# A change to a kernel

A Trainium2 kernel in Tile for eight cores. Each change is traced through the code before it is run; then its result is given, and at the end why.

## The inputs

From the reference program:

~~~python
D_MODEL = 1024
BATCH = 1
SEQ = 1024
DEPTH = 1
MLSTM_HEADS = 4
MLSTM_HEAD_DIM = 256
MLSTM_WIDTH = MLSTM_HEADS * MLSTM_HEAD_DIM
CONV_WIDTH = 4
CHUNK = 64
POOL_WINDOWS = (2, 4, 8, 16)
POOL_GROUPS = len(POOL_WINDOWS)
POOL_GROUP_DIM = 128
POOL_WIDTH = POOL_GROUPS * POOL_GROUP_DIM
N_BRANCHES = 2
D_FF = int(math.ceil((8 * D_MODEL / 3) / 256) * 256)
EPS = 1e-6
SPLIT_SIZES = (2 * MLSTM_WIDTH, MLSTM_WIDTH, MLSTM_WIDTH, MLSTM_HEADS, MLSTM_HEADS, POOL_WIDTH, N_BRANCHES * D_MODEL)
N_IN = sum(SPLIT_SIZES)
kernel_name = "hybrid_mlstm_pool_gated_block"
_drawn_inputs = setup_float32
def setup_float32(seed: int = 0) -> dict:
    key = jax.random.key(0)
    ks = jax.random.split(key, 20)
    nrm = lambda k, shape, scale: jax.random.normal(k, shape, jnp.float32) * scale
    return {
        "x": nrm(ks[0], (BATCH, SEQ, D_MODEL), 1.0),
        "norm1_g": 1.0 + nrm(ks[1], (DEPTH, D_MODEL), 0.02),
        "w_in": nrm(ks[2], (DEPTH, D_MODEL, N_IN), D_MODEL ** -0.5),
        "conv_qk": nrm(ks[3], (DEPTH, CONV_WIDTH, 2 * MLSTM_WIDTH), CONV_WIDTH ** -0.5),
        "b_igate": nrm(ks[4], (DEPTH, MLSTM_HEADS), 0.1),
        "b_fgate": jnp.tile(jnp.linspace(3.0, 6.0, MLSTM_HEADS, dtype=jnp.float32)[None], (DEPTH, 1))
                   + nrm(ks[5], (DEPTH, MLSTM_HEADS), 0.1),
        "mh_norm_g": 1.0 + nrm(ks[6], (DEPTH, MLSTM_WIDTH), 0.02),
        "w_pool": nrm(ks[7], (DEPTH, POOL_GROUPS, POOL_GROUP_DIM, POOL_GROUP_DIM), POOL_GROUP_DIM ** -0.5),
        "pool_scale": 1.0 + nrm(ks[8], (DEPTH, POOL_WIDTH), 0.1),
        "w_branch_a": nrm(ks[9], (DEPTH, MLSTM_WIDTH, D_MODEL), MLSTM_WIDTH ** -0.5),
        "w_branch_b": nrm(ks[10], (DEPTH, POOL_WIDTH, D_MODEL), POOL_WIDTH ** -0.5),
        "b_gate": nrm(ks[11], (DEPTH, N_BRANCHES * D_MODEL), 0.01),
        "w_out": nrm(ks[12], (DEPTH, D_MODEL, D_MODEL), D_MODEL ** -0.5),
        "norm2_g": 1.0 + nrm(ks[13], (DEPTH, D_MODEL), 0.02),
        "w_ffn_gate": nrm(ks[14], (DEPTH, D_MODEL, D_FF), D_MODEL ** -0.5),
        "w_ffn_up": nrm(ks[15], (DEPTH, D_MODEL, D_FF), D_MODEL ** -0.5),
        "w_ffn_down": nrm(ks[16], (DEPTH, D_FF, D_MODEL), D_FF ** -0.5),
        "final_norm_g": 1.0 + nrm(ks[17], (D_MODEL,), 0.02),
    }
def setup_float32(seed=0):
    import zlib
    import numpy as np
    out = dict(_drawn_inputs(seed))
    spreads = {}
    factors = {'norm1_g': 3.864,
     'b_igate': 64.0,
     'mh_norm_g': 8.0,
     'b_gate': 21.437,
     'norm2_g': 4.108,
     'final_norm_g': 8.251}
    for name, (base, spread) in spreads.items():
        noise = np.random.default_rng([zlib.crc32(name.encode()), seed]).standard_normal(out[name].shape)
        drawn = base * np.exp(spread * noise) if base else spread * noise
        out[name] = __import__('jax').numpy.asarray(drawn.astype(out[name].dtype))
    for name, factor in factors.items():
        out[name] = (out[name] * factor).astype(out[name].dtype)
    return out
def setup_inputs():
    return {k: jnp.asarray(v).astype(jnp.bfloat16) for k, v in setup_float32(0).items()}
~~~

## The kernel

This version passes the check below.

~~~python
import numpy as np
from concourse import bass, mybir
from concourse.libnrt import (
    TRN2_NUM_CORES_PER_NODE,
    PhysicalAddress,
    get_dma_mask_from_physical,
    logical_to_physical_core_id,
)
from concourse.kernels.custom_comms.operand import DstId, remote_transfer
NODE = TRN2_NUM_CORES_PER_NODE
BF = mybir.dt.bfloat16
F32 = mybir.dt.float32
I32 = mybir.dt.int32
ALU = mybir.AluOpType
ACT = mybir.ActivationFunctionType
ET = mybir.EngineType
EPS = 1e-6
NEG = -1.0e30
LN64 = float(np.log(64.0))
FH = 1408
FC = [(0, 512), (512, 512), (1024, 384)]
def input_shard_spec():
    return {
        "b_igate": (None, ("core_a", "core_b")),
        "b_fgate": (None, ("core_a", "core_b")),
        "mh_norm_g": (None, ("core_a", "core_b")),
        "w_ffn_gate": (None, None, "hbm"),
        "w_ffn_up": (None, None, "hbm"),
        "w_ffn_down": (None, "hbm", None),
    }
def phys_by_rank(arm):
    base = arm.logical - arm.logical % 8
    return [
        logical_to_physical_core_id(base + r, arm.node_id_4, trn_type="TRN2")
        for r in range(8)
    ]
def split_mask(mask, n):
    eng = [e for e in range(16) if mask >> e & 1]
    out, at = [], 0
    for i in range(n):
        k = (len(eng) - at) // (n - i)
        out.append(sum(1 << e for e in eng[at : at + k]))
        at += k
    return out
def pair_send(tc, cc, sem, moves):
    for arm in tc.SwitchCoreId([ET.Pool]):
        rank = arm.logical % 8
        to = phys_by_rank(arm)[rank ^ 1]
        pa = PhysicalAddress.from_phys(to)
        masks = split_mask(get_dma_mask_from_physical(arm.pa.phys, to), len(moves))
        cc.remote_dma_fused(
            [
                remote_transfer(
                    dst_ids=[DstId(rid=pa.rid, pnc=pa.pnc)],
                    dma_engine_mask=m,
                    remote_sem=sem.sem,
                    src=s,
                    dst=d,
                )
                for m, (s, d) in zip(masks, moves)
            ]
        )
    return 16
def rsqrt16(eng, tmp, out, x):
    n = x.shape[-1]
    y, w, y1 = tmp[:, 0:n], tmp[:, n : 2 * n], tmp[:, 2 * n : 3 * n]
    eng.tensor_scalar(y.bitcast(I32), x.bitcast(I32), -0.5, 1597463007.0, ALU.mult, ALU.add)
    for seed, c, dst in ((y, -3.0, y1), (y1, -12.0, out)):
        eng.tensor_tensor(w, seed, x, ALU.mult)
        eng.tensor_tensor(w, w, seed, ALU.mult)
        eng.scalar_tensor_tensor(dst, w, c, seed, ALU.add, ALU.mult)
def kernel(tc, ins, outs):
    nc = tc.nc
    out = outs[0]
    V, S, G, T, SP = nc.vector, nc.scalar, nc.gpsimd, nc.tensor, nc.sync
    x_d = ins["x"][0]
    w_in = ins["w_in"][0]
    with (
        tc.sbuf_pool(name="w", bufs=1) as wp,
        tc.sbuf_pool(name="a", bufs=1) as ap,
        tc.sbuf_pool(name="b", bufs=2) as bp,
        tc.psum_pool(name="pm", bufs=4) as pm,
        tc.psum_pool(name="pt", bufs=2) as pt,
        tc.psum_pool(name="ps", bufs=2) as ps,
    ):
        pid_v = V.partition_id()
        half_v = V.snap(pid_v % 2, min_val=0, max_val=1)
        oth_v = V.snap(1 - half_v, min_val=0, max_val=1)
        head_v = V.snap(pid_v // 2, min_val=0, max_val=3)
        pid_s = SP.partition_id()
        pid_g = G.partition_id()
        half_g = G.snap(pid_g % 2, min_val=0, max_val=1)
        xt = ap.tile([128, 8, 1024], BF, name="xt", tag="xt")
        wq = wp.tile([128, 8, 128], BF, name="wq", tag="q1")
        wk = wp.tile([128, 8, 128], BF, name="wk", tag="q2")
        wv = wp.tile([128, 8, 136], BF, name="wv", tag="q3")
        wo = wp.tile([128, 8, 2, 128], BF, name="wo", tag="q4")
        wgt = [wp.tile([128, 8, 512], BF, name=f"wgt{c}", tag=f"g{c}") for c in range(4)]
        wpi = wp.tile([128, 8, 512], BF, name="wpi", tag="g4")
        wpl = wp.tile([128, 4, 128], BF, name="wpl")
        wb = wp.tile([128, 4, 1024], BF, name="wb", tag="g5")
        def kview(ap_):
            return ap_.rearrange("(k p) c -> p k c", p=128)
        for b in range(4):
            SP.dma_start(out=xt[:, b, :], in_=x_d[b * 128 : (b + 1) * 128, :])
        SP.dma_start(out=wq[:], in_=kview(w_in[:, bass.ds(pid_s * 128, 128)]))
        SP.dma_start(out=wk[:], in_=kview(w_in[:, bass.ds(pid_s * 128 + 1024, 128)]))
        for b in range(4, 8):
            SP.dma_start(out=xt[:, b, :], in_=x_d[b * 128 : (b + 1) * 128, :])
        SP.dma_start(out=wv[:, :, 0:128], in_=kview(w_in[:, bass.ds(pid_s * 128 + 2048, 128)]))
        SP.dma_start(out=wv[:, :, 128:136], in_=kview(w_in[:, 4096:4104]))
        oth_s = SP.snap(pid_s + 1 - 2 * (pid_s % 2), min_val=0, max_val=7)
        SP.dma_start(out=wo[:, :, 0, :], in_=kview(w_in[:, bass.ds(pid_s * 128 + 3072, 128)]))
        SP.dma_start(out=wo[:, :, 1, :], in_=kview(w_in[:, bass.ds(oth_s * 128 + 3072, 128)]))
        gates = kview(w_in[:, 4616:6664])
        for c in range(4):
            SP.dma_start(out=wgt[c][:], in_=gates[:, :, c * 512 : (c + 1) * 512])
        SP.dma_start(out=wpi[:], in_=kview(w_in[:, 4104:4616]))
        SP.dma_start(out=wpl[:], in_=ins["w_pool"][0].rearrange("g c d -> c g d"))
        SP.dma_start(out=wb[:], in_=kview(ins["w_branch_b"][0]))
        n1g = ap.tile([128, 8], BF, name="n1g")
        G.dma_start(out=n1g[:], in_=ins["norm1_g"][0].rearrange("(k p) -> p k", p=128))
        cwq = ap.tile([128, 4], BF, name="cwq")
        cwk = ap.tile([128, 4], BF, name="cwk")
        cq = ins["conv_qk"][0]
        G.dma_start(out=cwq[:], in_=cq[:, bass.ds(pid_g * 128, 128)].rearrange("j p -> p j"))
        G.dma_start(out=cwk[:], in_=cq[:, bass.ds(pid_g * 128 + 1024, 128)].rearrange("j p -> p j"))
        bif = ap.tile([128, 2], BF, name="bif")
        G.dma_start(out=bif[:, 0:1], in_=ins["b_igate"][0:1, :].to_broadcast([128, 1]))
        G.dma_start(out=bif[:, 1:2], in_=ins["b_fgate"][0:1, :].to_broadcast([128, 1]))
        mhg = ap.tile([128, 2], BF, name="mhg")
        mh = ins["mh_norm_g"][0].rearrange("(t p) -> p t", p=128)
        G.dma_start(out=mhg[:, 0:1], in_=mh[:, bass.ds(half_g, 1)])
        G.dma_start(out=mhg[:, 1:2], in_=mh[:, bass.ds(1 - half_g, 1)])
        bgr = ap.tile([1, 2048], BF, name="bgr", tag="t4c")
        G.dma_start(out=bgr[:], in_=ins["b_gate"][0:1, :])
        psc = ap.tile([128, 4], BF, name="psc")
        G.dma_start(out=psc[:], in_=ins["pool_scale"][0].rearrange("(k p) -> p k", p=128))
        n2g = ap.tile([128, 8], BF, name="n2g")
        G.dma_start(out=n2g[:], in_=ins["norm2_g"][0].rearrange("(k p) -> p k", p=128))
        tt = np.arange(1024)
        cnt = np.stack([1.0 / np.minimum(tt + 1, w) for w in (2, 4, 8, 16)]).astype(np.float32)
        cnt = cnt.reshape(4, 8, 128).transpose(1, 0, 2)[:, :, :16].reshape(8, 64).copy()
        cnt_d = nc.inline_tensor(cnt, name="pool_counts")
        rc = ap.tile([128, 4, 128], F32, name="rc", tag="rc")
        for g, w in enumerate((2, 4, 8, 16)):
            G.memset(rc[:, g, :], 1.0 / w)
        G.dma_start(
            out=rc[:, :, 0:16],
            in_=cnt_d[bass.ds(pid_g, 1), :].rearrange("o (g j) -> o g j", g=4).to_broadcast([128, 4, 16]),
        )
        idb = ap.tile([128, 128], BF, name="idb")
        idf = ap.tile([128, 128], F32, name="idf")
        for t in (idb, idf):
            G.memset(t[:], 1.0)
            G.affine_select(out=t[:], in_=t[:], compare_op=ALU.is_equal, fill=0.0, base=0,
                            pattern=[[-1, 128]], channel_multiplier=1)
        caus = ap.tile([128, 128], F32, name="caus")
        G.memset(caus[:], 0.0)
        G.affine_select(out=caus[:], in_=caus[:], compare_op=ALU.is_ge, fill=NEG, base=0,
                        pattern=[[1, 128]], channel_multiplier=-1)
        mask0 = ap.tile([128, 128], F32, name="mask0")
        mask1 = ap.tile([128, 128], F32, name="mask1")
        G.memset(mask0[:, 64:128], 0.0)
        G.memset(mask1[:, 0:64], NEG)
        V.tensor_copy(mask0[:, 0:64], caus[:, bass.ds(half_v * 64, 64)])
        V.tensor_copy(mask1[:, 64:128], caus[:, bass.ds(half_v * 64, 64)])
        stri = ap.tile([8, 8], F32, name="stri")
        G.memset(stri[:], 1.0)
        G.affine_select(out=stri[:], in_=stri[:], compare_op=ALU.is_gt, fill=0.0, base=0,
                        pattern=[[1, 8]], channel_multiplier=-1)
        ohe = ap.tile([8, 2, 4], F32, name="ohe")
        G.memset(ohe[:], 1.0)
        for b in range(2):
            G.affine_select(out=ohe[:, b, :], in_=ohe[:, b, :], compare_op=ALU.is_equal, fill=0.0,
                            base=-b, pattern=[[-2, 4]], channel_multiplier=1)
        one8 = ap.tile([8, 128], F32, name="one8")
        G.memset(one8[:], 1.0)
        oneb = ap.tile([128, 128], BF, name="oneb")
        G.memset(oneb[:], 1.0)
        hT = ap.tile([128, 8, 1040], BF, name="hT", tag="hT")
        G.memset(hT[:, :, 0:16], 0.0)
        ssq = ap.tile([128, 8], F32, name="ssq")
        rstd = ap.tile([128, 8], F32, name="rstd")
        rt = ap.tile([128, 3], F32, name="rt")
        for b in range(8):
            junk = bp.tile([128, 1024], BF, name="junk", tag="w2", bufs=5)
            S.activation(junk[:], xt[:, b, :], ACT.Square, scale=0.5, accum_out=ssq[:, b : b + 1])
            V.tensor_scalar(ssq[:, b : b + 1], ssq[:, b : b + 1], 256 * EPS, None, ALU.add)
            rsqrt16(V, rt, rstd[:, b : b + 1], ssq[:, b : b + 1])
            h = bp.tile([128, 1024], BF, name="h", tag="w2", bufs=5)
            V.tensor_scalar(h[:], xt[:, b, :], rstd[:, b : b + 1], None, ALU.mult)
            tp = pt.tile([128, 8, 128], BF, name="tp")
            for k in range(8):
                T.transpose(tp[:, k, :], h[:, k * 128 : (k + 1) * 128], idb[:])
            V.tensor_tensor(
                hT[:, :, 16 + b * 128 : 16 + (b + 1) * 128], tp[:],
                n1g[:].unsqueeze(2).to_broadcast([128, 8, 128]), ALU.mult)
        xo = ap.tile([128, 1024], BF, name="xo")
        V.tensor_copy(xo[:], xt[:, bass.ds(pid_v, 1), :].rearrange("p o c -> p (o c)"))
        kT = ap.tile([128, 2, 1024], BF, name="kT")
        vin = ap.tile([128, 2, 8, 128], BF, name="vin")
        q2 = ap.tile([128, 2, 512], BF, name="q2")
        hmT = ap.tile([128, 4, 2, 2, 64], BF, name="hmT")
        h2T = vin
        prt = ap.tile([128, 1024], BF, name="prt")
        ev = ap.tile([128, 8, 1024], BF, name="ev", tag="xt")
        with tc.collective(
            replica_groups=[list(range(8))],
            shared_outs=[kT[:], vin[:], q2[:], hmT[:], prt[:], ev[:]],
            sems=5,
        ) as cc:
            zq = ap.tile([128, 1027], BF, name="zq", tag="z0")
            zk = ap.tile([128, 1027], BF, name="zk", tag="z1")
            G.memset(zq[:, 0:3], 0.0)
            G.memset(zk[:, 0:3], 0.0)
            qs = ap.tile([128, 512], BF, name="qs")
            for hf in range(2):
                for z, w in ((zq, wq), (zk, wk)):
                    p = pm.tile([128, 512], F32, name="mm")
                    for k in range(8):
                        T.matmul(p[:], w[:, k, :], hT[:, k, 16 + hf * 512 : 16 + hf * 512 + 512],
                                 start=(k == 0), stop=(k == 7))
                    S.copy(z[:, 3 + hf * 512 : 3 + hf * 512 + 512], p[:])
            zif = ap.tile([128, 8, 8], F32, name="zif")
            for b in range(0, 8, 2):
                p = pm.tile([128, 2, 136], F32, name="mm")
                for e in range(2):
                    for k in range(8):
                        c = 16 + (b + e) * 128
                        T.matmul(p[:, e, :], hT[:, k, c : c + 128], wv[:, k, :], start=(k == 0), stop=(k == 7))
                S.copy(vin[:, 0, b : b + 2, :], p[:, :, 0:128])
                V.tensor_copy(zif[:, b : b + 2, :], p[:, :, 128:136])
            for z, cw, isq in ((zk, cwk, False), (zq, cwq, True)):
                c = ap.tile([128, 1024], F32, name="cv", tag="t4b" if isq else "t4a")
                V.tensor_scalar(c[:], z[:, 3:1027], cw[:, 3:4], None, ALU.mult)
                for j in (2, 1, 0):
                    V.scalar_tensor_tensor(c[:], z[:, j : j + 1024], cw[:, j : j + 1], c[:], ALU.mult, ALU.add)
                th = bp.tile([128, 1024], BF, name="th", tag="w2", bufs=5)
                S.activation(th[:], c[:], ACT.Tanh, scale=0.5)
                if isq:
                    thv = th[:].rearrange("p (b h j) -> p b h j", b=8, h=2)
                    cv_ = c[:].rearrange("p (b h j) -> p b h j", b=8, h=2)
                    for dst, hh in ((qs[:], oth_v), (q2[:, 0, :], half_v)):
                        V.scalar_tensor_tensor(
                            dst.rearrange("p (b j) -> p b j", b=8),
                            thv[:, :, bass.ds(hh, 1), :].rearrange("p b h j -> p b (h j)"), 1.0,
                            cv_[:, :, bass.ds(hh, 1), :].rearrange("p b h j -> p b (h j)"), ALU.add, ALU.mult)
                else:
                    V.scalar_tensor_tensor(kT[:, 0, :], th[:], 1.0, c[:], ALU.add, ALU.mult)
            inc = pair_send(tc, cc, cc.sems[0], [
                (kT[:, 0, :], kT[:, 1, :]),
                (vin[:, 0, :, :].rearrange("p a b -> p (a b)"), vin[:, 1, :, :].rearrange("p a b -> p (a b)")),
                (qs[:], q2[:, 1, :]),
            ])
            cc.wait_inc(cc.sems[0], inc, acquire=[kT[:, 1, :], vin[:, 1], q2[:, 1, :]])
            hTh = wp.tile([128, 8, 8, 64], BF, name="hTh", tag="wa0")
            hv = hT[:, :, 16:1040].rearrange("p k (b h j) -> p k b h j", b=8, h=2)
            for k in range(8):
                V.tensor_copy(hTh[:, k], hv[:, k, :, bass.ds(half_v, 1), :].rearrange("p b h j -> p b (h j)"))
            so = ap.tile([128, 2, 512], BF, name="so", tag="so")
            for dt in range(2):
                p = pm.tile([128, 512], F32, name="mm")
                for k in range(8):
                    T.matmul(p[:], wo[:, k, dt, :], hTh[:, k].rearrange("p b j -> p (b j)"),
                             start=(k == 0), stop=(k == 7))
                S.activation(so[:, dt, :], p[:], ACT.Tanh, scale=0.5)
            mhf = ap.tile([128, 2], F32, name="mhf")
            V.tensor_scalar(mhf[:], mhg[:], 0.5, None, ALU.mult)
            for dt in range(2):
                V.tensor_scalar(so[:, dt, :], so[:, dt, :], 1.0, mhf[:, dt : dt + 1], ALU.add, ALU.mult)
            li = ap.tile([128, 8], F32, name="li")
            ff = ap.tile([128, 8], F32, name="ff")
            bf32 = ap.tile([128, 2], F32, name="bf32")
            V.tensor_copy(bf32[:], bif[:])
            zv = zif[:].rearrange("p b c -> p c b")
            V.tensor_scalar(li[:], zv[:, bass.ds(head_v, 1), :].rearrange("p o b -> p (o b)"),
                            bf32[:, 0:1], None, ALU.add)
            V.tensor_scalar(ff[:], zv[:, bass.ds(head_v + 4, 1), :].rearrange("p o b -> p (o b)"),
                            bf32[:, 1:2], None, ALU.add)
            na = ap.tile([128, 8], F32, name="na")
            V.scalar_tensor_tensor(na[:], ff[:], -1.0, ff[:], ALU.mult, ALU.min)
            S.activation(na[:], na[:], ACT.Exp)
            S.activation(na[:], na[:], ACT.Ln, bias=1.0)
            lf = ap.tile([128, 8], F32, name="lf")
            V.scalar_tensor_tensor(lf[:], ff[:], 0.0, na[:], ALU.min, ALU.subtract)
            p8 = ps.tile([8, 2, 128], F32, name="sm")
            T.transpose(p8[:, 0, :], li[:], idf[:])
            T.transpose(p8[:, 1, :], lf[:], idf[:])
            g8 = ap.tile([8, 4, 128], F32, name="g8")
            V.tensor_tensor_scan(g8[:, 0, :], one8[:], p8[:, 1, :], 0.0, ALU.mult, ALU.add)
            pc = ps.tile([128, 16], F32, name="sm")
            T.matmul(pc[0:8, 0:1], stri[:], g8[:, 0, 127:128], start=True, stop=True)
            B8, G8, M8 = g8[:, 1, :], g8[:, 2, :], g8[:, 3, :]
            V.tensor_scalar(B8, g8[:, 0, :], pc[0:8, 0:1], None, ALU.add)
            V.tensor_tensor(G8, p8[:, 0, :], B8, ALU.subtract)
            V.tensor_tensor_scan(M8, G8, G8, 0.0, ALU.max, ALU.max)
            px = ps.tile([1, 8], F32, name="sm")
            T.transpose(px[:], M8[:, 127:128], idf[0:8, 0:8])
            ex = ap.tile([1, 8], F32, name="ex")
            G.memset(ex[:], 0.0)
            px_s = ap.tile([1, 8], F32, name="px_s")
            V.tensor_copy(px_s[:], px[:])
            V.tensor_tensor_scan(ex[:, 1:8], px_s[:, 0:7], px_s[:, 0:7], 0.0, ALU.max, ALU.max)
            pcm = ps.tile([8, 1], F32, name="sm")
            T.matmul(pcm[:], ex[:], one8[0:1, 0:1], start=True, stop=True)
            V.tensor_scalar(M8, M8, pcm[:], None, ALU.max)
            own = ap.tile([8, 2, 64], F32, name="own")
            V.tensor_scalar(own[:, 0, :], M8[:, bass.ds(half_v * 64, 64)], -1.0, None, ALU.mult)
            V.scalar_tensor_tensor(own[:, 1, :], B8[:, bass.ds(half_v * 64, 64)], -1.0, own[:, 0, :],
                                   ALU.mult, ALU.add)
            S.activation(own[:, 1, :], own[:, 1, :], ACT.Exp)
            pgc = ps.tile([128, 16], F32, name="sm")
            T.transpose(pgc[:, 0:8], G8, idf[0:8, 0:8])
            for b in range(2):
                T.matmul(pgc[b * 64 : b * 64 + 64, 8:12], own[:, 1, :], ohe[:, b, :], start=True, stop=True)
            gcol = ap.tile([128, 8], F32, name="gcol")
            V.tensor_scalar(gcol[:], pgc[:, 0:8], -LN64, None, ALU.add)
            thr = ap.tile([128, 4], F32, name="thr")
            V.tensor_copy(thr[:], pgc[:, 8:12])
            pnm = pm.tile([128, 512], F32, name="mm")
            for b in range(8):
                T.matmul(pnm[:, b * 64 : (b + 1) * 64], idf[0:8, b : b + 1].to_broadcast([8, 128]), own[:, 0, :], start=True, stop=True)
            nm = ap.tile([128, 512], F32, name="nm", tag="nm")
            V.tensor_copy(nm[:], pnm[:])
            nmd = ap.tile([128, 2, 512], F32, name="nmd", tag="t4c")
            for par, mk in ((0, mask0), (1, mask1)):
                V.tensor_tensor(
                    nmd[:, par, :].rearrange("p (i c) -> p i c", i=4),
                    nm[:].rearrange("p (i c) -> p i c", i=4),
                    mk[:].unsqueeze(1).to_broadcast([128, 4, 128]), ALU.add)
            hTo = ap.tile([128, 8, 144], BF, name="hTo")
            V.tensor_copy(hTo[:], hT[:, :, bass.ds(pid_v * 128, 144)])
            gt = ap.tile([128, 2048], BF, name="gt", tag="t4a")
            for c in range(4):
                p = pm.tile([128, 512], F32, name="mm")
                for k in range(8):
                    T.matmul(p[:], hTo[:, k, 16:144], wgt[c][:, k, :], start=(k == 0), stop=False)
                T.matmul(p[:], oneb[0:1, :], bgr[:, c * 512 : (c + 1) * 512], start=False, stop=True)
                S.activation(gt[:, c * 512 : (c + 1) * 512], p[:], ACT.Tanh, scale=0.5)
            pT = ap.tile([128, 4, 144], F32, name="pT")
            for g in range(4):
                p = pm.tile([128, 144], F32, name="mm")
                for k in range(8):
                    T.matmul(p[:], wpi[:, k, g * 128 : (g + 1) * 128], hTo[:, k, :], start=(k == 0), stop=(k == 7))
                S.copy(pT[:, g, :], p[:])
            acc = pT
            for i, st in enumerate((1, 2, 4, 8)):
                nx = ap.tile([128, 4, 144], F32, name=f"pl{i}", tag=f"z{i % 2}")
                V.tensor_copy(nx[:, :, 0:st] if i else nx[:, :, 0:st], acc[:, :, 0:st])
                V.tensor_tensor(nx[:, i:, st:], acc[:, i:, st:], acc[:, i:, : 144 - st], ALU.add)
                if i:
                    V.tensor_copy(nx[:, 0:i, st:], acc[:, 0:i, st:])
                acc = nx
            pd = ap.tile([128, 4, 128], BF, name="pd")
            pw = bp.tile([128, 4, 128], F32, name="pw", tag="w2", bufs=5)
            V.tensor_tensor(pw[:], acc[:, :, 16:], rc[:], ALU.mult)
            V.tensor_tensor(pd[:], pw[:], pT[:, :, 16:], ALU.subtract)
            py = pm.tile([128, 4, 128], F32, name="mm")
            for g in range(4):
                T.matmul(py[:, g, :], wpl[:, g, :], pd[:, g, :], start=True, stop=True)
            yT = ap.tile([128, 4, 128], BF, name="yT")
            V.tensor_tensor(yT[:], py[:], psc[:].unsqueeze(2).to_broadcast([128, 4, 128]), ALU.mult)
            mb = ap.tile([128, 1024], F32, name="mb", tag="t4b")
            for c in range(2):
                p = pm.tile([128, 512], F32, name="mm")
                for g in range(4):
                    T.matmul(p[:], yT[:, g, :], wb[:, g, c * 512 : (c + 1) * 512], start=(g == 0), stop=(g == 3))
                V.scalar_tensor_tensor(mb[:, c * 512 : (c + 1) * 512], gt[:, 1024 + c * 512 : 1536 + c * 512], 1.0,
                                       p[:], ALU.add, ALU.mult)
            wa = [wp.tile([128, 4, 1024], BF, name=f"wa{i}", tag=f"wa{i}") for i in range(2)]
            wou = [wp.tile([128, 4, 1024], BF, name=f"wou{i}", tag=f"wou{i}") for i in range(2)]
            for i in range(2):
                SP.dma_start(out=wa[i][:], in_=kview(ins["w_branch_a"][0])[:, 4 * i : 4 * i + 4])
            for i in range(2):
                SP.dma_start(out=wou[i][:], in_=kview(ins["w_out"][0])[:, 4 * i : 4 * i + 4])
            wf = []
            for i, (c0, cn) in enumerate(FC):
                row = []
                for e, n in enumerate(("w_ffn_gate", "w_ffn_up")):
                    t = wp.tile([128, 8, cn], BF, name=f"wf{e}{i}", tag=f"g{2 * i + e}")
                    SP.dma_start(out=t[:], in_=kview(ins[n][0][:, c0 : c0 + cn]))
                    row.append(t)
                wf.append(row)
            wfd = ap.tile([128, 11, 1024], BF, name="wfd", tag="hT")
            fd = kview(ins["w_ffn_down"][0])
            SP.dma_start(out=wfd[:, 0:6], in_=fd[:, 0:6])
            SP.dma_start(out=wfd[:, 6:11], in_=fd[:, 6:11])
            fng = ap.tile([128, 1024], BF, name="fng", tag="rc")
            SP.dma_start(out=fng[:], in_=ins["final_norm_g"][None, :].to_broadcast([128, 1024]))
            vf = ap.tile([128, 8, 257], BF, name="vf")
            G.memset(vf[:, :, 256:257], 1.0)
            V.tensor_copy(vf[:, :, 0:128], vin[:, 0])
            V.tensor_copy(vf[:, :, 128:256], vin[:, 1])
            snd = wp.tile([128, 8, 2, 64], BF, name="snd", tag="q3")
            P = ap.tile([128, 8, 512], BF, name="P", tag="P")
            st4 = ap.tile([128, 4, 6], F32, name="st4")
            for j in range(8):
                i0 = j // 2
                n = 512 - 128 * i0
                s = pm.tile([128, 512], F32, name="mm")
                for dt in range(2):
                    T.matmul(s[:, 0:n], kT[:, dt, j * 128 : (j + 1) * 128], q2[:, dt, 128 * i0 :],
                             start=(dt == 0), stop=(dt == 1))
                d = bp.tile([128, 512], F32, name="d", tag="w2", bufs=5)
                S.activation(d[:, 0:128], nmd[:, j % 2, 128 * i0 : 128 * i0 + 128], ACT.Exp, bias=gcol[:, j : j + 1])
                if n > 128:
                    S.activation(d[:, 128:n], nm[:, 128 * i0 + 128 :], ACT.Exp, bias=gcol[:, j : j + 1])
                V.tensor_tensor(P[:, j, 128 * i0 :], s[:, 0:n], d[:, 0:n], ALU.mult)
                if j % 2:
                    i = i0
                    o = pm.tile([128, 257], F32, name="mm")
                    for jj in range(2 * i + 2):
                        T.matmul(o[:], P[:, jj, 128 * i : 128 * i + 128], vf[:, jj, :],
                                 start=(jj == 0), stop=(jj == 2 * i + 1))
                    t = st4[:, i, :]
                    V.tensor_scalar(t[:, 0:1], o[:, 256:257], -1.0, thr[:, i : i + 1], ALU.mult, ALU.max)
                    V.tensor_tensor(t[:, 0:1], t[:, 0:1], o[:, 256:257], ALU.max)
                    V.reciprocal(t[:, 1:2], t[:, 0:1])
                    jk = bp.tile([128, 256], F32, name="jk", tag="w2", bufs=5)
                    S.activation(jk[:], o[:, 0:256], ACT.Square, accum_out=t[:, 2:3])
                    V.tensor_scalar(t[:, 3:4], t[:, 2:3], t[:, 1:2], t[:, 1:2], ALU.mult, ALU.mult)
                    V.tensor_scalar(t[:, 3:4], t[:, 3:4], 256 * EPS, None, ALU.add)
                    rsqrt16(V, rt, t[:, 4:5], t[:, 3:4])
                    V.tensor_tensor(t[:, 5:6], t[:, 4:5], t[:, 1:2], ALU.mult)
                    hm = bp.tile([128, 256], BF, name="hm")
                    V.tensor_scalar(hm[:], o[:, 0:256], t[:, 5:6], None, ALU.mult)
                    tp = pt.tile([128, 2, 2, 64], BF, name="tp")
                    for dt in range(2):
                        T.transpose(tp[:, dt].rearrange("p b j -> p (b j)"), hm[:, dt * 128 : dt * 128 + 128], idb[:])
                    for dt, at in ((0, half_v), (1, oth_v)):
                        V.tensor_tensor(
                            snd[:, 2 * i : 2 * i + 2, bass.ds(at, 1), :].rearrange("p b o j -> p b (o j)"), tp[:, dt],
                            so[:, dt, 128 * i : 128 * i + 128].rearrange("p (b j) -> p b j", b=2), ALU.mult)
            inc = cc.remote_dma_broadcast_einops(
                hmT[:].rearrange("p h f t j -> p (h f) (t j)"), snd[:].rearrange("p s t j -> p s (t j)"),
                remote_sem=cc.sems[1], rearrange="R p S f -> S p R f")
            cc.wait_inc(cc.sems[1], inc, acquire=[hmT[:]])
            hmK = kT[:, 0, :]
            hk = hmK.rearrange("p (h t f j) -> p h t f j", h=4, t=2, f=2)
            for t in range(2):
                V.tensor_copy(hk[:, :, t], hmT[:, :, :, t, :])
            mix = wp.tile([128, 1024], BF, name="mix", tag="q1")
            for c in range(2):
                p = pm.tile([128, 512], F32, name="mm")
                for k in range(8):
                    T.matmul(p[:], hmK[:, k * 128 : (k + 1) * 128], wa[k // 4][:, k % 4, c * 512 : (c + 1) * 512],
                             start=(k == 0), stop=(k == 7))
                ma = bp.tile([128, 512], F32, name="ma", tag="w2", bufs=5)
                V.scalar_tensor_tensor(ma[:], gt[:, c * 512 : (c + 1) * 512], 1.0, p[:], ALU.add, ALU.mult)
                V.tensor_tensor(mix[:, c * 512 : (c + 1) * 512], ma[:], mb[:, c * 512 : (c + 1) * 512], ALU.add)
            tp = pt.tile([128, 8, 128], BF, name="tp")
            for k in range(8):
                T.transpose(tp[:, k, :], mix[:, k * 128 : (k + 1) * 128], idb[:])
            mixT = wp.tile([128, 8, 128], BF, name="mixT", tag="q2")
            S.copy(mixT[:], tp[:])
            x2 = wp.tile([128, 1024], F32, name="x2", tag="q4")
            ss2 = ap.tile([128, 4], F32, name="ss2")
            for c in range(2):
                p = pm.tile([128, 512], F32, name="mm")
                for k in range(8):
                    T.matmul(p[:], mixT[:, k, :], wou[k // 4][:, k % 4, c * 512 : (c + 1) * 512], start=(k == 0), stop=(k == 7))
                V.scalar_tensor_tensor(x2[:, c * 512 : (c + 1) * 512], p[:], 0.5,
                                       xo[:, c * 512 : (c + 1) * 512],
                                       ALU.mult, ALU.add)
                junk = bp.tile([128, 1024], BF, name="junk", tag="w2", bufs=5)
                S.activation(junk[:, 0:512], x2[:, c * 512 : (c + 1) * 512], ACT.Square, scale=0.5, accum_out=ss2[:, c : c + 1])
            V.scalar_tensor_tensor(ss2[:, 2:3], ss2[:, 0:1], 256 * EPS, ss2[:, 1:2], ALU.add, ALU.add)
            rsqrt16(V, rt, ss2[:, 3:4], ss2[:, 2:3])
            h = bp.tile([128, 1024], BF, name="h", tag="w2", bufs=5)
            V.tensor_scalar(h[:], x2[:], ss2[:, 3:4], None, ALU.mult)
            tp = pt.tile([128, 8, 128], BF, name="tp")
            for k in range(8):
                T.transpose(tp[:, k, :], h[:, k * 128 : (k + 1) * 128], idb[:])
            V.tensor_tensor(h2T[:, 0], tp[:], n2g[:].unsqueeze(2).to_broadcast([128, 8, 128]), ALU.mult)
            inc = pair_send(tc, cc, cc.sems[2], [
                (h2T[:, 0].rearrange("p k c -> p (k c)"), h2T[:, 1].rearrange("p k c -> p (k c)"))])
            cc.wait_inc(cc.sems[2], inc, acquire=[h2T[:, 1]])
            acts = ap.tile([128, 2, FH], BF, name="acts", tag="P")
            act = [acts[:, g, :] for g in range(2)]
            for g in range(2):
                for ci, (c0, cn) in enumerate(FC):
                    pg = pm.tile([128, 512], F32, name="mm")
                    for k in range(8):
                        T.matmul(pg[:, 0:cn], h2T[:, g, k, :], wf[ci][0][:, k, :], start=(k == 0), stop=(k == 7))
                    pu = pm.tile([128, 512], F32, name="mm")
                    for k in range(8):
                        T.matmul(pu[:, 0:cn], h2T[:, g, k, :], wf[ci][1][:, k, :], start=(k == 0), stop=(k == 7))
                    sg = bp.tile([128, 512], F32, name="sg", tag="w2", bufs=5)
                    S.activation(sg[:, 0:cn], pg[:, 0:cn], ACT.Silu)
                    V.tensor_tensor(act[g][:, c0 : c0 + cn], sg[:, 0:cn], pu[:, 0:cn], ALU.mult)
            y = ap.tile([128, 1024], F32, name="y", tag="t4c")
            ssf = ap.tile([128, 4], F32, name="ssf")
            pso = ap.tile([128, 1024], BF, name="pso", tag="so")
            for g in (1, 0):
                aT = ap.tile([128, 11, 128], BF, name=f"aT{g}", tag=f"z{g}")
                for k0, kn in ((0, 8), (8, 3)):
                    tp = pt.tile([128, 8, 128], BF, name="tp")
                    for k in range(kn):
                        T.transpose(tp[:, k, :], act[g][:, (k0 + k) * 128 : (k0 + k + 1) * 128], idb[:])
                    V.tensor_copy(aT[:, k0 : k0 + kn, :], tp[:, 0:kn, :])
                for c in range(2):
                    p = pm.tile([128, 512], F32, name="mm")
                    for k in range(11):
                        T.matmul(p[:], aT[:, k, :], wfd[:, k, c * 512 : (c + 1) * 512], start=(k == 0), stop=(k == 10))
                    if g == 1:
                        S.copy(pso[:, c * 512 : (c + 1) * 512], p[:])
                    else:
                        V.tensor_tensor(y[:, c * 512 : (c + 1) * 512], p[:], x2[:, c * 512 : (c + 1) * 512], ALU.add)
                if g == 1:
                    inc = pair_send(tc, cc, cc.sems[3], [(pso[:], prt[:])])
                    cc.wait_inc(cc.sems[3], inc, acquire=[prt[:]])
                    V.tensor_tensor(x2[:], x2[:], prt[:], ALU.add)
            for c in range(2):
                junk = bp.tile([128, 1024], BF, name="junk", tag="w2", bufs=5)
                S.activation(junk[:, 0:512], y[:, c * 512 : (c + 1) * 512], ACT.Square, scale=0.5, accum_out=ssf[:, c : c + 1])
            V.scalar_tensor_tensor(ssf[:, 2:3], ssf[:, 0:1], 256 * EPS, ssf[:, 1:2], ALU.add, ALU.add)
            rsqrt16(V, rt, ssf[:, 3:4], ssf[:, 2:3])
            yo = ap.tile([128, 1024], BF, name="yo", tag="nm")
            V.scalar_tensor_tensor(yo[:], y[:], ssf[:, 3:4], fng[:], ALU.mult, ALU.mult)
            inc = cc.remote_dma_broadcast_einops(ev[:], yo[:], remote_sem=cc.sems[4], repeat="R p f -> S p R f")
            cc.wait_inc(cc.sems[4], inc, acquire=[ev[:]])
        SP.dma_start(out=out[0].rearrange("(r p) f -> p r f", r=8), in_=ev[:])
~~~

## The check

Each version is built for the chip and then run in the instruction-level simulator with its race detector on. The run must end, and the outputs must be finite and agree with the reference within bounds. A version can fail by a data race, a semaphore race, a deadlock, NaN or inf, wrong values, a read of memory that it has not written, or a refusal by the build. The simulator fills memory that was never written with NaN and refuses most reads of bytes that still belong to an earlier tile. Tile gives a tile its slot at its first write; tiles of one tag take their slots in the order in which the code first writes them, while other ready work may be reordered; a deadlock over slots is found when the kernel is built.

## Change 1, to the kernel above

~~~diff
--- before.py
+++ after.py
@@ -83,6 +83,7 @@
         tc.psum_pool(name="pt", bufs=2) as pt,
         tc.psum_pool(name="ps", bufs=2) as ps,
     ):
+        pid0 = nc.partition_id()
         pid_v = V.partition_id()
         half_v = V.snap(pid_v % 2, min_val=0, max_val=1)
         oth_v = V.snap(1 - half_v, min_val=0, max_val=1)
@@ -518,6 +519,25 @@
             rsqrt16(V, rt, ssf[:, 3:4], ssf[:, 2:3])
             yo = ap.tile([128, 1024], BF, name="yo", tag="nm")
             V.scalar_tensor_tensor(yo[:], y[:], ssf[:, 3:4], fng[:], ALU.mult, ALU.mult)
-            inc = cc.remote_dma_broadcast_einops(ev[:], yo[:], remote_sem=cc.sems[4], repeat="R p f -> S p R f")
-            cc.wait_inc(cc.sems[4], inc, acquire=[ev[:]])
-        SP.dma_start(out=out[0].rearrange("(r p) f -> p r f", r=8), in_=ev[:])
+            total = set()
+            for arm in tc.SwitchCoreId([ET.Pool]):
+                rank = arm.logical % 8
+                chip = phys_by_rank(arm)
+                to = chip[0]
+                total.add(sum(get_dma_mask_from_physical(c, to).bit_count() for c in chip))
+                pa = PhysicalAddress.from_phys(to)
+                cc.remote_dma_fused(
+                    [
+                        remote_transfer(
+                            dst_ids=[DstId(rid=pa.rid, pnc=pa.pnc)],
+                            dma_engine_mask=get_dma_mask_from_physical(arm.pa.phys, to),
+                            remote_sem=cc.sems[4].sem,
+                            src=yo[:],
+                            dst=ev[:, rank, :],
+                        )
+                    ]
+                )
+            with tc.If(pid0 == 0):
+                (n_in,) = total
+                cc.wait_inc(cc.sems[4], n_in, acquire=[ev[:]])
+                SP.dma_start(out=out[0].rearrange("(r p) f -> p r f", r=8), in_=ev[:])
~~~

### Trace

1. The diff, hunk by hunk.
   - Hunk 1 adds `pid0 = nc.partition_id()`, a core number not tied to one engine handle. It touches no tile.
   - Hunk 2a removes the last `remote_dma_broadcast_einops` from `yo` into `ev`, with its wait on `cc.sems[4]` and the unconditional store of `out`.
   - Hunk 2b adds a Pool switch in which each core sends `yo[:]` to `ev[:, rank, :]` of `chip[0]`, raising `cc.sems[4]` there, and collects `total`.
   - Hunk 2c adds `tc.If(pid0 == 0)`, holding the wait for `n_in`, the acquire of `ev` and the SP store. The store now stands inside the collective.
   - No pool, tag, PSUM bank or tile size changes.

2. Shapes. `yo` is `[128, 1024]` bf16, 2048 bytes per partition. `ev` is `[128, 8, 1024]` bf16, so `ev[:, rank, :]` is also `[128, 1024]`, at byte offset 2048*rank. Rank 0 fills bytes 0 to 2047, rank 3 fills 6144 to 8191 and rank 7 fills 14336 to 16383, the end of the row. The eight slices are disjoint and cover the tile. The partition comes from dim 0 in both operands and the last dim is contiguous. Source and destination are both SBUF bf16, so there is no cast.

3. Does the slot order match the output? The store views `out[0]` as `(r p) f -> p r f`, so rank r lands in rows 128r to 128r+127. Core r computes rows from `xt[:, bass.ds(pid_v, 1), :]`, block pid. `rank = arm.logical % 8` must therefore equal the partition id. `pair_send` already uses `rank ^ 1` as the partner of halves taken from `pid_v % 2`, which agrees with that numbering. Rank 0 sends to itself into `ev[:, 0, :]`, so its own block is not missing.

4. Who receives? `phys_by_rank(arm)` lists physical ids for base+0 to base+7, so `chip[0]` is logical base+0. The receiver under the If is partition 0. These are the same core in an eight-core run. The other seven receive nothing on `cc.sems[4]`.

5. The semaphore count. Is `n_in` what arrives? `pair_send` with three moves splits a mask by `split_mask`: for 16 engines, k = 16//3 = 5, then 11//2 = 5, then 6. It waits for 16 = 5+5+6, so a transfer raises the remote semaphore once per engine in its mask. With one move the whole mask of 16 gives 16. In the new code the transfer from core c uses `get_dma_mask_from_physical(c, to)` whole, and `total` adds `bit_count()` of the same function for all eight c, self included. First sender c = chip[0], middle c = chip[3], last c = chip[7]: each mask is counted once and used once. The wait asks for the full sum, so no partial set of arrivals can meet it. With at most 16 engines each, the sum is at most 128.

6. Is `total` one value when it is unpacked? The Python body runs for each arm and each adds the sum over its own chip's list. Arms of one chip give one number. Where arms are traced for several chips, the unpack needs equal sums per chip. A mask that depends on relative position within a chip gives that. The mask function's body is not printed, so that stays a small doubt.

7. Legality of a fused self-send. The mask from a core to itself comes from an unprinted function. If it were empty, the transfer could not carry block 0. The removed broadcast wrote all eight slots of `ev` by `R p f -> S p R f`, its own among them, so a self route exists in that call. Whether the mask helper gives one is not shown by the printed lines. This doubt remains open, at modest weight.

8. Can a fast peer write `ev` on core 0 while `xt` still lives in that slot? `ev` shares tag `xt` with bufs=1. The last reader of `xt` is the copy to `xo`, before the collective. `ev[:]` is named in `shared_outs`, which the collective makes ready across the replica group of all eight. Further, a peer reaches its send of `yo` only after `cc.wait_inc(cc.sems[1], ...)`, which needs core 0's `snd`. Core 0 sends `snd` from inside the collective, after its matmuls over `hT`, all of which derive from `xt`. The copy to `xo` alone is not upstream of `snd`; the `shared_outs` declaration is what covers it.

9. Order on the sending side. `yo` is written by `V.scalar_tensor_tensor` over all 1024 columns, and the Pool DMA names `src=yo[:]`, so the tracked read-after-write places a wait before it. Nothing reuses tag `nm` afterwards. No later instruction overwrites `yo` on the seven senders. Core 0 counts data landed at its own SBUF.

10. Order on the receiving side. Inside the If, `wait_inc` acquires `ev[:]` and `SP.dma_start` reads `ev[:]`, so the store depends on the acquire. The Trainium skill's page on DMA says that only the full count means all the data has landed, and each of the eight senders' full share is in `n_in`. `cc.sems[4]` has no other user, so no foreign increment can fill the count.

11. Does the conditional unbalance anything? The block contains one wait and one store, and no core-crossing send. A core that skips it owes nothing to a peer. The sends stand before the If on every core, so core 0 cannot enter its wait with a peer's send placed behind a condition. There is no cycle: the peers' sends depend only on `yo`, which depends on `cc.sems[3]` and the pair exchange before it. The store has moved inside the collective, but it reads a local tile and writes local DRAM.

12. What of `out` on cores 1 to 7? They no longer write it. If the check reads each core's copy, those stay unwritten and would show as NaN. The check text speaks of "the outputs" without saying which core's copy is read, and the printed lines give no output sharding. The output is one full `[1, 1024, 1024]` tensor that every core formerly wrote whole, so a comparison that takes the first core's copy finds it complete. This is the largest open point.

13. Numbers. The bytes in core 0's `ev` are the same bf16 `yo` blocks as before, so accuracy is unchanged.

14. Weighing. No fault is certain. The open points are whose copy of `out` is read (step 12), the self mask (step 7) and the single-member set (step 6). The riskiest new access is core 0's store from `ev` after eight independent senders. It is closed by `cc.wait_inc(cc.sems[4], n_in, acquire=[ev[:]])` with `n_in` summed from the same masks. The forecast is a pass, with unwritten outputs on the other cores as the main alternative.

Verdict before the run: it passes the check (chance of passing: 69 in 100).

### Result

The version passed the check.

## Why change 1 passed

A near version deadlocked:

~~~text
concourse.bass_interp.DeadlockException: Deadlock detected!
 Core 0 deadlocked waiting for Sem105 (collective_4_88), sem=96 is_ge 128 in instruction I-11340
 Core 0 deadlocked waiting for Sem97 (barrier_Pool_Activation_PE_DVE_SP_release), sem=0 is_ge 1 in instruction I-6644
~~~

From that version to this one:

~~~diff
--- before.py
+++ after.py
@@ -520,7 +520,10 @@
             yo = ap.tile([128, 1024], BF, name="yo", tag="nm")
             V.scalar_tensor_tensor(yo[:], y[:], ssf[:, 3:4], fng[:], ALU.mult, ALU.mult)
+            total = set()
             for arm in tc.SwitchCoreId([ET.Pool]):
                 rank = arm.logical % 8
-                to = phys_by_rank(arm)[0]
+                chip = phys_by_rank(arm)
+                to = chip[0]
+                total.add(sum(get_dma_mask_from_physical(c, to).bit_count() for c in chip))
                 pa = PhysicalAddress.from_phys(to)
                 cc.remote_dma_fused(
@@ -536,4 +539,5 @@
                 )
             with tc.If(pid0 == 0):
-                cc.wait_inc(cc.sems[4], 128, acquire=[ev[:]])
+                (n_in,) = total
+                cc.wait_inc(cc.sems[4], n_in, acquire=[ev[:]])
                 SP.dma_start(out=out[0].rearrange("(r p) f -> p r f", r=8), in_=ev[:])
~~~

The riskiest place is the count of arrivals on `cc.sems[4]` of the receiving core. Each sender raises it once per DMA engine in its mask. The eight masks come from `get_dma_mask_from_physical(c, to)` and need not all hold 16 engines.

The near version announced 8 × 16 = 128. Its message shows `collective_4_88` at `sem=96 is_ge 128`, 32 short. The second wait, on the barrier release at 0, is likely a consequence.

This version forms the count from the masks it sends with: `total.add(sum(get_dma_mask_from_physical(c, to).bit_count() for c in chip))`. `(n_in,) = total` then builds only if every arm gives the same value. With the same senders and masks and a run that ends without a race, that value must be 96. The split into eight masks is not printed.

`cc.wait_inc` only declares the gain and itself holds no engine. The SP store, which reads the acquired `ev[:]`, is held until all 96 have come. The join pads the arms in which `pid0` is not 0, so the kernel-end wait does not hang the other seven cores.

The rule of one increment per engine of the mask is pinned by the code (`split_mask`, `return 16`) together with the message and the pass. The DMA page supports that only the full count means landed data.

The trace in hindsight. Step 5 decided it: each mask is "counted once and used once". Its bound "at most 128" holds, but it never asks whether the sum is less; the message gives 96.

Step 11 is incomplete where it says that `yo` "depends on `cc.sems[3]` and the pair exchange before it". `yo` also needs `hmT` from all eight cores through `cc.sems[1]`, as step 8 says. No cycle follows. Step 11 also omits the kernel-end wait on the seven cores that skip the block.

Steps 6 and 7 rest on the unprinted mask function, and step 8 on unprinted `shared_outs` behaviour. The pass settles the single-member set, the self-send in the simulator, and step 12: core 0's `out` is enough for this check.

To carry over. When a symmetric broadcast becomes a fused gather to one core, sum the engines of the masks actually sent rather than assuming 16 per sender, and check which cores the announced count binds.
